# A change to a kernel

A Trainium2 kernel in raw Bass. Each change is traced through the code before it is run; then its result is given, and at the end why.

## The inputs

From the reference program:

~~~python
D_MODEL = 1024
BATCH = 1
SEQ = 512
DEPTH = 1
GROUP_HEADS = 4
HEAD_DIM = 64
GROUP_WIDTH = GROUP_HEADS * HEAD_DIM
N_GROUPS = 4
D_MIX = N_GROUPS * GROUP_WIDTH
IN_SIZES = (GROUP_WIDTH, GROUP_WIDTH, GROUP_WIDTH, GROUP_WIDTH, GROUP_HEADS, GROUP_HEADS, GROUP_WIDTH, GROUP_WIDTH, GROUP_WIDTH, GROUP_WIDTH, GROUP_WIDTH, GROUP_WIDTH, GROUP_WIDTH, GROUP_WIDTH, GROUP_WIDTH, GROUP_WIDTH)
N_IN = sum(IN_SIZES)
MLSTM_F_OFFSET = 4 * GROUP_WIDTH + GROUP_HEADS
MLSTM_CHUNK = 64
HGRN_CHUNK = 64
SCONV_WIDTH = 3
MOBA_BLOCK = 256
MOBA_TOPK = 3
MOBA_QCHUNK = 32
REL_BUCKETS = 32
REL_MAX_DIST = 128
N_MEM = 256
CROSS_HEADS = 4
CROSS_HEAD_DIM = 128
CROSS_WIDTH = CROSS_HEADS * CROSS_HEAD_DIM
D_FF = 2816
FFN_CONV_WIDTH = 3
RMS_EPS = 1e-6
NEG_BIG = -1e30
DEPTH_2 = 2
A_Q_HEADS = 8
A_KV_HEADS = 2
A_GROUP = A_Q_HEADS // A_KV_HEADS
A_WINDOW = 128
A_BLOCK = 128
B_HEADS = 8
GRID_W = 64
NA_KH = 8
NA_KW = 16
RET_HEADS = 8
RET_DK = D_MODEL // RET_HEADS
RET_CHUNK = 128
def setup_inputs(seed=0):
    out = dict(first_inputs(seed))
    for name, value in second_inputs(seed + 1).items():
        if name != "x":
            out[name + "_2"] = value
    return out
def setup_inputs(seed=0):
    import zlib
    import numpy as np
    out = dict(_drawn_inputs(seed))
    spreads = {}
    factors = {'mlstm_norm': 3.037,
     'hgrn_norm': 2.92,
     'ffn_conv_b': 8.0,
     'attn_norm_e_2': 8.0,
     'q_norm_a_2': 8.0,
     'k_norm_a_2': 8.0,
     'sink_a_2': 6.083,
     'q_norm_b_2': 8.0,
     'k_norm_b_2': 8.0,
     'rpb_b_2': 8.0,
     'ret_norm_o_2': 4.645,
     'ret_gn_o_2': 8.0,
     'mlp_norm_2': 3.254}
    for name, (base, spread) in spreads.items():
        noise = np.random.default_rng([zlib.crc32(name.encode()), seed]).standard_normal(out[name].shape)
        drawn = base * np.exp(spread * noise) if base else spread * noise
        out[name] = jnp.asarray(drawn.astype(out[name].dtype))
    for name, factor in factors.items():
        out[name] = (out[name] * factor).astype(out[name].dtype)
    return out
~~~

## The kernel

This version passes the check below. Parts that the changes do not touch are left out, as marked.

~~~python
from contextlib import ExitStack
import numpy as np
import concourse.bass as bass
from concourse import mybir
F32 = mybir.dt.float32
F32R = mybir.dt.float32r
U32 = mybir.dt.uint32
ALU = mybir.AluOpType
ACT = mybir.ActivationFunctionType
AX_X = mybir.AxisListType.X
AX_XY = mybir.AxisListType.XY
P = 128
D = 1024
KT = D // P
N = 512
T = N // P
M = 256
HD = 64
G = 256
# ... lines 20 to 49 left out
ODD_HEADS = (range(0, RH // 2 + 1), range(RH // 2 + 1, RH))
# ... lines 51 to 53 left out
FIRST = {}
_n = 0
for _name, _count in ORDER:
    FIRST[_name] = _n
# ... lines 58 to 68 stand in the diff
                  ("norm_cross_post", 8), ("norm_ffn_pre", 8), ("norm_ffn_post", 8), ("attn_norm_e_2", 8),
                  ("mlp0", 8), ("ret_norm_o_2", 8), ("mlp1", 8), ("b_in", 28), ("b_gates", 1),
                  ("mlstm_norm", 2), ("hgrn_norm", 2), ("hgrn_lb", 2), ("sconv_w", 6),
# ... lines 72 to 76 left out
NSTAT = 16
LEVELS = (64, 32, 16, 8, 4, 2, 1)
CCOL = {}
# ... lines 80 to 82 left out
    CCOL[_name] = _c
    _c += _w
CONSTS = _c
# ... lines 86 to 101 left out
    for n, half in enumerate(LEVELS):
# ... lines 103 to 121 left out
def build(nc, x_in, mem_in, w_in, par_in, con_in, moba_in, alibi_in, na_in, dist_in, out):
    with ExitStack() as ctx:
        def sb(name, shape, dt=F32):
            return ctx.enter_context(nc.sbuf_tensor(name, shape, dt))
        def sem(name):
            return ctx.enter_context(nc.semaphore(name))
        gemm_ps = ctx.enter_context(nc.psum_tensor("gemm_ps", [P, 2, N], F32))
        score_ps = ctx.enter_context(nc.psum_tensor("score_ps", [P, 2, N], F32))
        turn_ps = ctx.enter_context(nc.psum_tensor("turn_ps", [P, 2, N], F32))
        out_ps = ctx.enter_context(nc.psum_tensor("out_ps", [P, 2, N], F32))
        x = sb("x", [P, KT, N])
        xh = sb("xh", [P, KT, N], F32R)
        xl = sb("xl", [P, KT, N], F32R)
        raw_at = nc.sbuf_base
        raw = sb("raw", [P, RING, KT * P])
        wl = nc.alloc_sbuf_tensor_at("wl", [P, RING, KT * P], F32R, offset=raw_at)
        wh = sb("wh", [P, RING, KT * P], F32R)
# ... lines 139 to 144 left out
        tmp = sb("tmp", [P, 2, N])
        ARENA = 43 * N
        arena_at = nc.sbuf_base
        arena = sb("arena", [P, ARENA])
        con = sb("con", [P, CONSTS])
        small = sb("small", [P, 64])
        eps = sb("eps", [P, 4])
        par = sb("par", [P, PARAMS])
        arena_r = nc.alloc_sbuf_tensor_at("arena_r", [P, ARENA], F32R, offset=arena_at)
        def region(first, blocks, dt=F32):
            a = (arena if dt is F32 else arena_r)[:, first * N:(first + blocks) * N]
            return a.rearrange("p (b n) -> p b n", n=N)
        def c_(name, w, p0=0, p1=P):
            return con[p0:p1, CCOL[name]:CCOL[name] + w]
        ident = c_("ident", P)
        ones = c_("ones", P)
        def p_(name, i, p0=0, p1=P):
            return par[p0:p1, PCOL[name] + i:PCOL[name] + i + 1]
        proj1 = region(0, W_IN_P)
        M_Q, M_K, M_V, M_O, C_B, C_C, C_H, A_Q, A_K, A_V, H_Q, H_F, H_I, H_G = range(0, W_IN_P, 2)
        edge = region(28, 4)
        conv_padded = arena[:, 24 * N:25 * N + 4]
        values1 = arena[:, 32 * N:34 * N].rearrange("p (t c) -> p t c", c=G)
        mixed = region(34, 2)
# ... lines 169 to 175 stand in the diff
        def diagonal(w):
            return y_all[:, w * 4 * N:w * 4 * N + 5 * N].rearrange("p (j c) -> p j c", c=N + P)[:, :, 0:P]
# ... lines 178 to 198 left out
        def later_unit(i):
            return FIRST["in"] + 1 + len(FIRST_BLOCKS) + i
# ... lines 201 to 208 left out
        def pair_items(kind):
            items = []
            for b in range(2 if kind == "moba" else 4):
                for t in range(T):
                    lo, hi = (0, t + 1) if kind == "moba" else (max(t - 1, 0), min(t + 2, T))
                    qs, ks = slice(t * P, (t + 1) * P), slice(lo * P, hi * P)
                    it = dict(nk=(hi - lo) * P, tile=t, group=b, last=t == T - 1, first=t == 0, turned=False, sink=None)
                    heads = [slice((2 * b + s) * HD, (2 * b + s + 1) * HD) for s in range(2)]
# ... lines 217 to 223 stand in the diff
                                  sink=par[:, PCOL["sink"] + 2 * b:PCOL["sink"] + 2 * b + 2],
                                  v=[[values_a[:, c, s * HD:(s + 1) * HD] for c in range(lo, hi)] for s in range(2)])
                    else:
                        it.update(q=proj2[:, E_BQ + b, qs], k=proj2[:, E_BK + b, ks], to=4 + b, turned=True,
                                  bias=[na_bias[t][:, 2 * b + s, :] for s in range(2)],
# ... lines 229 to 234 left out
        pair_turned = (tmp, sq)
        cross_q = region(4, 4)
# ... lines 237 to 246 stand in the diff
        constants_in = sem("constants_in")
        x_in_sem = [sem(f"x_in_{b}") for b in range(KT)]
        moba_table_in = sem("moba_table_in")
        memory_in = sem("memory_in")
        layer_tables_in = sem("layer_tables_in")
        distances_in = sem("distances_in")
        unit_in = [sem(f"unit_in{k}") for k in range(RING)]
        high_split = sem("high_split")
        unit_split = sem("unit_split")
        unit_done = sem("unit_done")
        emptied = sem("emptied")
        block_ready = sem("block_ready")
        high_made = sem("high_made")
        proj_raw = sem("proj_raw")
        proj_ready = sem("proj_ready")
        act_step = sem("act_step")
        dve_step = sem("dve_step")
        at_pe, at_act, at_dve = sem("at_pe"), sem("at_act"), sem("at_dve")
        rhs_ready = sem("rhs_ready")
        square_ready = sem("square_ready")
        square_made = sem("square_made")
        square_added = sem("square_added")
        square_used = sem("square_used")
        std_ready = sem("std_ready")
        rows_ready = sem("rows_ready")
        spread_ready = sem("spread_ready")
# ... lines 273 to 281 stand in the diff
        exp_ready = sem("exp_ready")
# ... lines 283 to 285 left out
        keys_ready = sem("keys_ready")
        item_done = sem("item_done")
        high_ready = sem("high_ready")
        group_used = sem("group_used")
        gate_arg = sem("gate_arg")
        gate_fun = sem("gate_fun")
        gate_rows = sem("gate_rows")
        bound_ready = sem("bound_ready")
        bound_used = sem("bound_used")
# ... lines 295 to 297 left out
        cols_ready = sem("cols_ready")
# ... lines 299 to 317 left out
            def take(s, by=1):
                taken[s] = taken.get(s, 0) + by
                eng.wait_ge(s, taken[s])
# ... lines 321 to 354 left out
        def _(pe):
            take, taken = counter(pe)
            meetings, blocks_split = [0], [0]
            def meet():
                meetings[0] += 1
                pe.drain().then_inc(at_pe, 1)
                pe.wait_ge(at_act, meetings[0])
                pe.wait_ge(at_dve, meetings[0])
# ... lines 363 to 412 left out
            def column_sum(b, width=N, bank=0):
                take(square_ready)
                pe.matmul(turn_ps[:, bank, 0:width], ones, sq[:, b % 2, 0:width], start=(b == 0),
                          stop=(b == KT - 1)).then_inc(square_used, 1)
# ... lines 417 to 425 left out
            def head_norm(nb):
                for b in range(nb):
                    take(square_ready)
                    w = CCOL["stat"] + NSTAT - 2 * b
                    pe.matmul(turn_ps[:, 0, :], con[:, w:w + P], sq[:, b % 2, :], start=(b == 0),
                              stop=(b == nb - 1)).then_inc(square_used, 1)
                spread(nb, roots)
# ... lines 433 to 441 left out
            def turn_values(blocks):
                for i, a in enumerate(blocks):
                    if i >= 2:
                        take(copied_v)
                    for t in range(a.shape[1] // P):
                        m = pe.transpose(turn_ps[:, i % 2, t * P:(t + 1) * P], a[:, t * P:(t + 1) * P], ident)
                    m.then_inc(turned_v, 1)
                take(copied_v, min(2, len(blocks)))
# ... lines 450 to 527 left out
            def fill(count=1):
                for _ in range(count):
# ... lines 530 to 559 stand in the diff
                            weighted(h, w, k, start=(k == 0), stop=(k == T - 1))
                            m = pe.matmul(turn_ps[0:4, 1, k * P:N], con[:, CCOL["col"] + 4 - h:CCOL["col"] + 8 - h],
                                          w[:, k * N + k * P:(k + 1) * N], start=(h == 0 and k == 0),
# ... lines 563 to 570 stand in the diff
                turn_values([proj1[:, H_I, :], proj1[:, H_I + 1, :]])
                fill(FILL_START - 1)
                for b in range(2):
                    take(level_ready)
                    q1, q2, q3 = level_kq[1][1], edge[:, 0, :], edge[:, 1, :]
                    for s in range(2):
                        r = slice(s * HD, (s + 1) * HD)
                        for j, i, q in ((0, 1, q1), (1, 2, q1), (2, 3, q1), (0, 2, q2), (1, 3, q2), (0, 3, q3)):
                            bank, col = (0, i * P) if j == 0 else (1, (i if j == 1 else 0) * P)
# ... lines 580 to 605 left out
            def retention(h, s):
# ... lines 607 to 643 left out
                elif s == 4:
                    take(square_added)
                    pe.matmul(turn_ps[:, 0, :], ones, sq[:, 0, :], start=True, stop=True).then_inc(square_used, 1)
                    take(square_made, 2)
            pe.wait_ge(inputs_in, 32)
# ... lines 649 to 666 stand in the diff
                if u >= 2:
                    column_sum(u - 2)
# ... lines 669 to 673 left out
            for n in range(FIRST["co"], FIRST["co"] + U_CO):
                pe.wait_ge(unit_split, n + 1)
                pe.wait_ge(emptied, n - 1)
# ... lines 677 to 682 left out
                last.then_inc(unit_done, 1)
# ... lines 684 to 781 left out
        def _(act):
            take, taken = counter(act)
            meetings, steps = [0], [0]
            def meet():
                meetings[0] += 1
                act.drain().then_inc(at_act, 1)
                act.wait_ge(at_pe, meetings[0])
                act.wait_ge(at_dve, meetings[0])
            def step(ins):
                steps[0] += 1
                ins.then_inc(act_step, 1)
                act.wait_ge(act_step, steps[0])
# ... lines 794 to 829 left out
            def finish_norm(dst, width=N, bank=0):
                take(square_used, 2)
                act.activation(dst, turn_ps[:, bank, 0:width], ACT.Sqrt, bias=eps[:, 0:1],
                               scale=1.0 / D).then_inc(std_ready, 1)
            def stored(n0):
                def ready(b):
                    raise_to(n0 + b + 3)
                    act.wait_ge(emptied, n0 + b + 1)
                return ready
# ... lines 839 to 844 left out
            def head_norm(src):
                squares(src, len(src))
                act.activation(roots, turn_ps[:, 0, :], ACT.Sqrt, bias=eps[:, 0:1],
                               scale=1.0 / HD).then_inc(std_ready, 1)
            def copy_values(dst, src=turn_ps):
                for i, o in enumerate(dst):
                    take(turned_v)
                    w = o.shape[1] * P
                    act.activation(o, src[:, i % 2, 0:w].rearrange("p (t c) -> p t c", c=P),
                                   ACT.Identity).then_inc(copied_v, 1)
# ... lines 855 to 880 left out
            def pair_attention(items, whole=False, between=lambda i: None, wide=False):
# ... lines 882 to 893 left out
                def copies(i, it):
# ... lines 895 to 897 left out
                    act.activation(pair_turned[i % 2][:, :, 0:it["nk"]], turn_ps[:, :, 0:it["nk"]],
                                   ACT.Identity).then_inc(probs_copied, 1)
                def outputs(i, it):
                    act.wait_ge(item_done, items0 + i + 1)
                    if whole:
                        act.activation(y[:, 5 + it["group"], :], out_ps[:, it["group"] % 2, :],
                                       ACT.Identity).then_inc(high_ready, 1)
# ... lines 905 to 909 left out
                    act.activation(o, a, ACT.Identity).then_inc(high_ready, 1)
                n = len(items)
                for i in range(n + 4):
# ... lines 913 to 918 left out
                    between(i)
# ... lines 920 to 956 stand in the diff
                    add_bias(n, b)
                take(gate_arg)
                act.activation(small[:, 18:20], small[:, 16:18], ACT.Exp).then_inc(gate_fun, 1)
                act.wait_ge(bias_added, 2)
                for b in range(2):
                    m = act.activation(proj1[:, H_F + b, :], proj1[:, H_F + b, :], ACT.Sigmoid)
                m.then_inc(gate_fun, 1)
# ... lines 964 to 966 left out
                m.then_inc(gate_fun, 1)
                for n, b in first[2:]:
                    add_bias(n, b)
                act.wait_ge(bias_added, len(first))
# ... lines 971 to 973 left out
                m.then_inc(gate_fun, 1)
                copy_values([values1[:, :, b * P:(b + 1) * P] for b in range(2)])
                take(gate_arg)
                for b in range(2):
# ... lines 978 to 987 left out
                    act.activation(edge[:, 2, :], edge[:, 3, :], ACT.Exp).then_inc(gate_fun, 1)
                    if b:
                        take(weights_used)
                    for s in range(2):
# ... lines 992 to 995 left out
                        act.activation(w[:, 2 * N + 3 * P:3 * N], turn_ps[:, 1, 0:P],
                                       ACT.Identity).then_inc(far_copied, 1)
                    for lev in range(len(LEVELS)):
                        if lev:
                            take(gate_arg)
                            act.activation(edge[:, 2, :], edge[:, 3, :], ACT.Exp).then_inc(gate_fun, 1)
                            raise_to(later_unit(FILL_START + len(FILL_LEVELS) * b + lev - 1) + 3)
                        if lev - 2 in FILL_LEVELS:
                            fill()
# ... lines 1005 to 1011 stand in the diff
            def high(j):
                take(tile_weighted)
                act.activation(ret_w[0][:, j, :], tmp[:, j % 2, :], ACT.Copy).then_inc(weights_high, 1)
# ... lines 1015 to 1050 left out
            def table_piece(to, src):
                act.dma_start(to, src).then_inc(layer_tables_in, 16)
            def gated():
                b = 0
                for p in range(len(FF1_PARTS)):
                    for i in range(FF1_PARTS[p]):
# ... lines 1057 to 1060 left out
                        act.activation(sq[:, b % 2, :], tmp[:, b % 2, :], ACT.Silu,
                                       bias=p_("ffn_conv_b", b)).then_inc(hidden_raw, 1)
# ... lines 1063 to 1069 left out
                if b == 2:
                    raise_to(0)
            prepare(x, "norm_mix_pre", xh, loaded)
# ... lines 1073 to 1095 stand in the diff
            copy_values([cross_v[:, :, b * P:(b + 1) * P] for b in range(4)])
            attention(cross_items())
            meet()
            def crossed(b):
                raise_to(FIRST["co"] + b // 2 + 3)
                act.wait_ge(emptied, FIRST["co"] + b // 2 + 1)
# ... lines 1102 to 1104 left out
            act.wait_ge(emptied, FIRST["fdown1"] + KT)
# ... lines 1106 to 1179 left out
        def _(dve):
            take, taken = counter(dve)
            meetings = [0]
            def meet():
                meetings[0] += 1
                dve.drain().then_inc(at_dve, 1)
                dve.wait_ge(at_pe, meetings[0])
                dve.wait_ge(at_act, meetings[0])
            def done(ins, s=dve_step):
                ins.then_inc(s, 1)
                take(s)
            def stt(o, a, scalar, b, op0, op1, s=dve_step):
                done(dve.scalar_tensor_tensor(out=o, in0=a, scalar=scalar, in1=b, op0=op0, op1=op1), s)
            def split(a, h, l, s=dve_step):
                done(dve.tensor_copy(h, a))
                done(dve.tensor_tensor(l, a, h.bitcast(F32), ALU.subtract), s)
            def low(src, gain, h, l, b, s=rhs_ready, width=N):
                take(high_made)
                stt(l[:, b, 0:width], src[:, b, 0:width], p_(gain, b), h[:, b, 0:width].bitcast(F32), ALU.mult,
                    ALU.subtract, s)
            def inverse(a=None):
                a = rstd[:, :] if a is None else a
                take(std_ready)
                done(dve.reciprocal(a, a))
# ... lines 1204 to 1208 left out
            def scaled(n, dst, s=None, rows=P, width=N, rs=None, factor=1.0, src=None, bank=None):
                dve.wait_ge(unit_done, n + 1)
                a = gemm_ps[0:rows, n % 2 if bank is None else bank, 0:width]
                r = (rstd if rs is None else rs)[0:rows, 0:width]
                if src is not None:
                    a, r = src(a), src(r)
                stt(dst, a, factor, r, ALU.mult, ALU.mult, emptied)
            def head_rows(rows=roots):
                take(std_ready)
                done(dve.reciprocal(rows, rows), rows_ready)
            def head_norm(blocks, gains):
                head_rows()
                for b, a in enumerate(blocks):
                    take(spread_ready)
                    stt(a, a, gains[b], score_ps[:, b % 2, :], ALU.mult, ALU.mult, spread_used)
            filled = [0]
            def fill(count=1):
# ... lines 1226 to 1241 stand in the diff
                    done(dve.tensor_tensor(square_sum, sq[:, 0, :], sq[:, 1, :], ALU.add), square_added)
                elif 1 < b < KT - 1:
                    done(dve.tensor_tensor(square_sum, square_sum, sq[:, b % 2, :], ALU.add), square_added)
            def store(n0, first, squared=False):
                for b in range(KT):
                    store_one(n0, b, first)
                    if squared:
                        add_square(b)
            def store_one(n0, b, first):
                dve.wait_ge(unit_done, n0 + b + 1)
                ps = gemm_ps[:, (n0 + b) % 2, :]
                if first:
                    done(dve.tensor_copy(y[:, b, :], ps), emptied)
                else:
                    done(dve.tensor_tensor(y[:, b, :], y[:, b, :], ps, ALU.add), emptied)
            def add(n0, gain=None, h=None, l=None):
                for b in range(KT):
                    dve.wait_ge(unit_done, n0 + b + 1)
                    done(dve.tensor_tensor(x[:, b, :], x[:, b, :], gemm_ps[:, (n0 + b) % 2, :], ALU.add), emptied)
# ... lines 1261 to 1269 stand in the diff
                    s = 8 * (i % 3)
                    if i >= 3:
# ... lines 1272 to 1282 left out
                    done(dve.tensor_tensor(xl[:, it["to"], :], out_ps[:, it["group"] % 2, :],
                                           xh[:, it["to"], :].bitcast(F32), ALU.subtract), group_used)
# ... lines 1285 to 1293 left out
            def pair_attention(items, between=lambda i: None, whole=False, wide=False):
# ... lines 1295 to 1330 left out
                for i in range(n + 4):
# ... lines 1332 to 1335 left out
                    if i >= 4 and items[i - 4]["last"]:
# ... lines 1337 to 1349 stand in the diff
                done(dve.tensor_copy(gate_g[r, :], gate_a[f, :]))
# ... lines 1351 to 1372 stand in the diff
                    w = weights[h % 2]
# ... lines 1374 to 1397 stand in the diff
                stt(o, u[:, 2:N + 2], w[2], o, ALU.mult, ALU.add, s)
            def hgrn():
                lb = par[:, PCOL["hgrn_lb"]:PCOL["hgrn_lb"] + 2]
                a, e, r = small[:, 16:18], small[:, 18:20], small[:, 20:22]
                first = [(FIRST["in"] + 1 + i, proj1[:, b, :]) for i, b in enumerate(FIRST_BLOCKS)]
# ... lines 1403 to 1411 left out
                for b in range(2):
                    f = proj1[:, H_F + b, :]
                    done(dve.tensor_scalar(f, f, r[:, b:b + 1], e[:, b:b + 1], ALU.mult, ALU.add),
# ... lines 1415 to 1421 stand in the diff
                done(dve.memset(reset.rearrange("p (t c) -> p t c", c=P)[:, :, 0:1], 0.0))
                take(gate_fun)
# ... lines 1424 to 1540 left out
            def gated():
# ... lines 1542 to 1544 left out
                for p in range(len(FF1_PARTS)):
                    for i in range(FF1_PARTS[p]):
# ... lines 1547 to 1550 left out
                        dve.wait_ge(unit_done, n + 2)
# ... lines 1552 to 1555 left out
                    if p:
                        store(FIRST[f"fdown{p - 1}"], p == 1)
# ... lines 1558 to 1593 stand in the diff
                if b < 7:
# ... lines 1595 to 1603 left out
            for i in range(U_CO):
                n = FIRST["co"] + i
                dve.wait_ge(unit_done, n + 1)
# ... lines 1607 to 1683 left out
def _blocks(w, nkt=KT, start=0):
    k, m = w.shape
    a = w[start * P:(start + nkt) * P].reshape(nkt, P, m // P, P).transpose(2, 1, 0, 3).reshape(m // P, P, nkt * P)
    return np.pad(a, ((0, 0), (0, 0), (0, KT * P - nkt * P)))
def _stream(inp):
    units = []
    w = inp["w_in"][0]
    cuts = np.cumsum([G] * 4 + [4, 4] + [G] * 10)
    cols = np.split(w, cuts[:-1], axis=1)
# ... lines 1693 to 1699 stand in the diff
    units.append(a.transpose(0, 2, 1, 3).reshape(U_CO, P, KT * P))
# ... lines 1701 to 1712 left out
    pair = np.array([0, 4, 1, 5, 2, 6, 3, 7])
# ... lines 1714 to 1720 left out
    for half in range(2):
        heads = []
# ... lines 1723 to 1748 left out
    for name, src in (("qa", "q_norm_a_2"), ("ka", "k_norm_a_2"), ("qb", "q_norm_b_2"), ("kb", "k_norm_b_2")):
# ... lines 1750 to 1767 left out
    for t, lo, hi in ((0, 0, 2), (1, 0, 3), (3, 2, 4)):
# ... lines 1769 to 1773 left out
        row = kr[None] - qr[:, None] + 7
# ... lines 1775 to 1800 left out
~~~

## The check

Each version is built for the chip and then run in the instruction-level simulator with its race detector on. The run must end, and the outputs must be finite and agree with the reference within bounds. A version can fail by a data race, a semaphore race, a deadlock, NaN or inf, wrong values, a read of memory that it has not written, or a refusal by the build. The simulator fills memory that was never written with NaN and refuses most reads of bytes that still belong to an earlier tile.

## Change 1, to the kernel above

~~~diff
--- before.py
+++ after.py
@@ -58,11 +58,13 @@
     _n += _count
 UNITS = _n
 RING = 4
-FILL_START, FILL_LEVELS, FILL_MLSTM = 3, (0, 1, 2, 3, 4, 5), 5
+FILL_START, FILL_LEVELS = 3, (0, 1, 2, 3, 4, 5)
 W_IN_P = 28
 FIRST_BLOCKS = (22, 23, 24, 25, 20, 21, 26, 27)
-LATER_BLOCKS = tuple(range(0, 20))
-assert FILL_START + 2 * len(FILL_LEVELS) + FILL_MLSTM == len(LATER_BLOCKS)
+LATER_BLOCKS = (0, 1, 2, 3, 4, 5, 14, 15, 16, 17, 18, 19, 6, 7, 10, 12, 8, 11, 13, 9)
+KEY_BLOCKS = (2, 3, 16, 17)
+BESIDE = {0: 15, 2: 16, 3: 17, 4: 18, 5: 19}
+assert FILL_START + 2 * len(FILL_LEVELS) + len(BESIDE) == len(LATER_BLOCKS)
 PCOL = {}
 _c = 0
 for _name, _w in (("norm_mix_pre", 8), ("norm_mix_post", 8), ("mem_norm", 8), ("norm_cross_pre", 8),
@@ -169,7 +171,15 @@
         mixed_m = region(41, 2)
         gates = arena[:, 36 * N:37 * N]
         gate_a, gate_b, gate_g = (arena[:, (37 + k) * N:(38 + k) * N] for k in range(3))
-        moba_bias = region(8, 4)
+        moba_bias = region(20, 4)
+        values_moba = arena[:, 4 * N:6 * N].rearrange("p (t c) -> p t c", c=G)
+        def bound(h, j):
+            w = N - j * P
+            if h % 2 == 0:
+                a = 28 * N + (0, 4 * P, 7 * P, 9 * P)[j]
+            else:
+                a = 42 * N if j == 0 else 28 * N + 10 * P + (0, 3 * P, 5 * P)[j - 1]
+            return arena[:, a:a + w]
         level_kq = ((tmp[:, 0, :], tmp[:, 1, :]), (sq[:, 0, :], sq[:, 1, :]))
         log_decay = region(40, 2)
         weights = (y_all[:, 0:4 * N], y_all[:, 4 * N:8 * N])
@@ -217,7 +227,7 @@
                     if kind == "moba":
                         it.update(q=proj1[:, A_Q + b, qs], k=proj1[:, A_K + b, ks], to=4 + b,
                                   bias=[moba_bias[:, 2 * b + s, (3 - t) * P:4 * P] for s in range(2)],
-                                  v=[[values1[:, c, r] for c in range(lo, hi)] for r in heads])
+                                  v=[[values_moba[:, c, r] for c in range(lo, hi)] for r in heads])
                     elif kind == "window":
                         it.update(q=proj2[:, E_AQ + b, qs], k=proj2[:, E_AK, ks], to=b,
                                   bias=[alibi[:, 2 * b + s, (lo - t + 1) * P:(hi - t + 1) * P] for s in range(2)],
@@ -237,10 +247,11 @@
         cross_k = arena[:, 28 * N:30 * N].rearrange("p (b m) -> p b m", m=M)
         cross_vf = arena[:, 30 * N:32 * N].rearrange("p (b m) -> p b m", m=M)
         cross_v = arena[:, 13 * N:15 * N].rearrange("p (t c) -> p t c", c=N)
-        mem_raw = arena[:, 20 * N:24 * N].rearrange("p (b m) -> p b m", m=M)
+        mem_raw = arena[:, 28 * N:32 * N].rearrange("p (b m) -> p b m", m=M)
         mem_h = arena_r[:, 36 * N:40 * N].rearrange("p (b m) -> p b m", m=M)
         mem_l = arena_r[:, 0:4 * N].rearrange("p (b m) -> p b m", m=M)
         mem_rstd = arena[:, 40 * N:40 * N + M]
+        mem_sq = tmp[:, 1, :].rearrange("p (s m) -> p s m", m=M)
         square_sum = tmp[:, 0, :]
         roots = y[:, 4, :]
         inputs_in = sem("inputs_in")
@@ -273,9 +284,11 @@
         spread_used = sem("spread_used")
         turned_v = sem("turned_v")
         bias_added = sem("bias_added")
-        conv_done = sem("conv_done")
         copied_v = sem("copied_v")
-        values_free = sem("values_free")
+        gate_logs = sem("gate_logs")
+        gate_sums = sem("gate_sums")
+        recurrence_copied = sem("recurrence_copied")
+        outputs_open = sem("outputs_open")
         scores_ready = sem("scores_ready")
         scores_used = sem("scores_used")
         logits_ready = sem("logits_ready")
@@ -530,30 +543,31 @@
                     unit(later_unit(filled[0]), xh, xl)
                     filled[0] += 1
             def mlstm():
-                turn_values([proj1[:, M_V, :], proj1[:, M_V + 1, :]])
-                fill()
                 take(gate_rows)
                 for t in range(T):
-                    m = pe.transpose(turn_ps[:, 0, 4 * t:4 * t + 4], gate_b[0:4, t * P:(t + 1) * P], ident[0:4, 0:4])
+                    m = pe.transpose(score_ps[:, 0, 4 * t:4 * t + 4], gate_b[0:4, t * P:(t + 1) * P], ident[0:4, 0:4])
                 m.then_inc(cols_turned, 1)
+                pe.wait_ge(bias_added, len(FIRST_BLOCKS) + 12)
+                turn_values([proj1[:, b, :] for b in (M_V, M_V + 1, A_V, A_V + 1)])
                 take(cols_ready)
                 take(gate_rows)
-                take(keys_ready, 2)
+                def limits(h):
+                    pe.matmul(turn_ps[:, 0, :], con[:, CCOL["row"] + h * P:CCOL["row"] + (h + 1) * P],
+                              gate_a, start=True, stop=True).then_inc(bound_ready, 1)
+                limits(0)
+                take(recurrence_copied)
                 for h in range(4):
                     w = weights[h % 2]
-                    kb = (M_K if h % 2 else M_V) + h // 2
-                    if h >= 1:
-                        take(bound_used)
-                    pe.matmul(turn_ps[:, 0, :], con[:, CCOL["row"] + h * P:CCOL["row"] + (h + 1) * P],
-                              gate_a, start=True, stop=True).then_inc(bound_ready, 1)
-                    if h < FILL_MLSTM - 1:
-                        fill()
+                    r = slice((h % 2) * HD, (h % 2 + 1) * HD)
+                    take(bound_used)
+                    if h < 3:
+                        limits(h + 1)
                     for j in range(T + 2):
                         if j < T:
                             if h > 0 or j >= 2:
                                 take(scores_used)
-                            pe.matmul(score_ps[:, j % 2, j * P:N], proj1[:, kb, j * P:(j + 1) * P],
-                                      proj1[:, M_Q + h // 2, j * P:N], start=True, stop=True).then_inc(scores_ready, 1)
+                            pe.matmul(score_ps[:, j % 2, j * P:N], proj1[r, M_K + h // 2, j * P:(j + 1) * P],
+                                      proj1[r, M_Q + h // 2, j * P:N], start=True, stop=True).then_inc(scores_ready, 1)
                         if j >= 2:
                             k = j - 2
                             take(weights_ready)
@@ -563,8 +577,39 @@
                                           stop=(h == 3 and k == T - 1), skip_group_check=True)
                     m.then_inc(weights_used, 1)
                 take(scores_used, 2)
-                take(bound_used)
-                spread(2, gate_b)
+            def spread_one(b, rows):
+                w = CCOL["pair"] + b * P
+                pe.matmul(gemm_ps[:, b % 2, :], con[:, w:w + P], rows, start=True, stop=True).then_inc(spread_ready, 1)
+            def mixer_stat(b):
+                take(square_ready)
+                w = CCOL["stat"] + NSTAT - 2 * b
+                pe.matmul(gemm_ps[:, 1, :], con[:, w:w + P], y[:, 6 + b % 2, :], start=(b == 0),
+                          stop=(b == 3)).then_inc(square_used, 1)
+            def finish_mixers(i):
+                if i == 1:
+                    pe.wait_ge(emptied, later_unit(BESIDE[0]) + 1)
+                    take(rows_ready)
+                    for b in range(2):
+                        spread_one(b, gate_b)
+                    take(recurrence_copied)
+                if i == 2:
+                    take(spread_used, 2)
+                if i in (2, 3):
+                    for b in (2 * (i - 2), 2 * (i - 2) + 1):
+                        mixer_stat(b)
+                if i in BESIDE:
+                    n = later_unit(BESIDE[i])
+                    pe.wait_ge(unit_split, n + 1)
+                    pe.wait_ge(emptied, n)
+                    products(n, KT, xh, xl, N, bank=0)
+                if i == 6:
+                    pe.wait_ge(emptied, later_unit(19) + 1)
+                    take(rows_ready)
+                if i in (6, 7):
+                    if i == 7:
+                        take(spread_used, 2)
+                    for b in (2 * (i - 6), 2 * (i - 6) + 1):
+                        spread_one(b, y[:, 8, :])
             def hgrn():
                 fill(1)
                 pe.wait_ge(bias_added, 4)
@@ -649,18 +694,36 @@
             meet()
             units(FIRST["in"], 1 + len(FIRST_BLOCKS), xh, xl, fresh=True, summing=True)
             hgrn()
-            meet()
             mlstm()
-            meet()
-            for kt in range(KT):
-                column_sum(kt, M, 1)
-            head_norm(4)
-            meet()
-            turn_values([proj1[:, A_V, :], proj1[:, A_V + 1, :]])
-            take(keys_ready)
-            pair_attention(pair_items("moba"), wide=True)
-            meet()
-            units(FIRST["mix"], KT, xh, xl)
+            pair_attention(pair_items("moba"), finish_mixers, wide=True)
+            take(spread_used, 2)
+            def memory_sum(b):
+                take(square_ready)
+                pe.matmul(turn_ps[:, 1, 0:M], ones, mem_sq[:, b % 2, :], start=(b == 0),
+                          stop=(b == KT - 1)).then_inc(square_used, 1)
+            mix = FIRST["mix"]
+            for u in range(KT):
+                pe.wait_ge(unit_split, mix + u + 1)
+                pe.wait_ge(emptied, mix + u - 1)
+                if u == 0:
+                    o = gemm_ps[:, mix % 2, :]
+                    order = (6, 7, 0, 1, 2, 3, 4, 5)
+                    for k, kt in enumerate(order):
+                        if kt < 4 or kt > 5:
+                            pe.wait_ge(rhs_ready, blocks_split[0] + k + 1)
+                        else:
+                            pe.wait_ge(group_used, kt - 3)
+                        w = slice(kt * P, (kt + 1) * P)
+                        pe.matmul(o, wh[:, mix % RING, w], xh[:, kt, :], start=(k == 0), stop=False)
+                        pe.matmul(o, wh[:, mix % RING, w], xl[:, kt, :], start=False, stop=False)
+                        m = pe.matmul(o, wl[:, mix % RING, w], xh[:, kt, :], start=False, stop=(k == KT - 1))
+                    m.then_inc(unit_done, 1)
+                    blocks_split[0] += 6
+                else:
+                    products(mix + u, KT, xh, xl, N)
+                if u < 4:
+                    memory_sum(2 * u)
+                    memory_sum(2 * u + 1)
             added_sum()
             for u in range(8):
                 unit(FIRST["memory"] + u, mem_h, mem_l, width=M)
@@ -920,37 +983,55 @@
                 taken[item_done] = items0 + n
             filled = [0]
             def add_bias(n, b):
+                key = b in KEY_BLOCKS
                 raise_to(n + 3)
                 act.wait_ge(emptied, n + 1)
-                act.activation(proj1[:, b, :], proj1[:, b, :], ACT.Identity,
-                               bias=p_("b_in", b)).then_inc(bias_added, 1)
+                act.activation(proj1[:, b, :], proj1[:, b, :], ACT.Identity, bias=p_("b_in", b),
+                               scale=HD ** -0.5 if key else 1.0).then_inc(bias_added, 1)
             def fill(count=1):
                 for _ in range(count):
                     add_bias(later_unit(filled[0]), LATER_BLOCKS[filled[0]])
                     filled[0] += 1
-            def mlstm():
+            def gate_logarithms():
                 f = slice(32, 36)
                 step(act.activation(gate_a[f, :], gates[f, :], ACT.Abs))
                 step(act.activation(gate_a[f, :], gate_a[f, :], ACT.Exp, scale=-1.0))
-                act.activation(gate_b[f, :], gate_a[f, :], ACT.Ln, bias=1.0).then_inc(gate_fun, 1)
-                copy_values([values1[:, :, b * P:(b + 1) * P] for b in range(2)])
-                act.drain().then_inc(values_free, 1)
-                fill()
+                act.activation(gate_b[f, :], gate_a[f, :], ACT.Ln, bias=1.0).then_inc(gate_logs, 1)
+            def mlstm():
                 take(cols_turned)
-                act.activation(small[:, 32:48], turn_ps[:, 0, 0:16], ACT.Identity).then_inc(cols_ready, 1)
-                take(gate_arg)
+                act.activation(small[:, 32:48], score_ps[:, 0, 0:16], ACT.Identity).then_inc(cols_ready, 1)
+                copy_values([v[:, :, b * P:(b + 1) * P] for v in (values1, values_moba) for b in range(2)])
+                take(gate_sums)
                 step(act.activation(gates[0:4, :], gates[0:4, :], ACT.Exp, scale=-1.0))
                 for h in range(4):
                     take(bound_used)
                     for j in range(T):
-                        m = act.activation(edge[:, j, j * P:N], edge[:, j, j * P:N], ACT.Exp)
+                        m = act.activation(bound(h, j), bound(h, j), ACT.Exp)
                     m.then_inc(gate_fun, 1)
-                    if h < FILL_MLSTM - 1:
-                        fill()
+                    if h == 1:
+                        act.wait_ge(bias_added, len(FIRST_BLOCKS) + 14)
+                        for b in range(2):
+                            m = act.activation(proj1[:, M_O + b, :], proj1[:, M_O + b, :], ACT.Sigmoid)
+                        m.then_inc(outputs_open, 1)
                 take(weights_used, 4)
                 act.activation(gate_g[0:4, :], turn_ps[0:4, 1, :], ACT.Abs).then_inc(gate_fun, 1)
                 for b in range(2):
-                    step(act.activation(proj1[:, M_O + b, :], proj1[:, M_O + b, :], ACT.Sigmoid))
+                    m = act.activation(mixed_m[:, b, :], out_ps[:, b, :], ACT.Identity)
+                m.then_inc(recurrence_copied, 1)
+                act.dma_start(arena[:, 28 * N:32 * N], mem_in).then_inc(memory_in, 16)
+            def finish_mixers(i):
+                if i == 2:
+                    take(square_used, 2)
+                    act.wait_ge(spread_used, 2)
+                if i in (0, 2):
+                    for b, m in enumerate((mixed, mixed_m)[i // 2][:, b, :] for b in range(2)):
+                        act.activation(y[:, 6 + b, :], m, ACT.Square).then_inc(square_ready, 1)
+                if i == 4:
+                    take(square_used, 2)
+                    act.activation(y[:, 8, :], gemm_ps[:, 1, :], ACT.Sqrt, bias=eps[:, 0:1],
+                                   scale=1.0 / HD).then_inc(std_ready, 1)
+                if i in BESIDE:
+                    add_bias(later_unit(BESIDE[i]), LATER_BLOCKS[BESIDE[i]])
             def hgrn():
                 first = [(FIRST["in"] + 1 + i, b) for i, b in enumerate(FIRST_BLOCKS)]
                 for n, b in first[0:2]:
@@ -1005,7 +1086,9 @@
                     fill(sum(lev in FILL_LEVELS for lev in (5, 6)))
                 take(weights_used)
                 for b in range(2):
-                    step(act.activation(mixed[:, b, :], out_ps[:, b, :], ACT.Identity))
+                    m = act.activation(mixed[:, b, :], out_ps[:, b, :], ACT.Identity)
+                m.then_inc(recurrence_copied, 1)
+                act.dma_start(arena[:, 20 * N:24 * N], moba_in).then_inc(moba_table_in, 16)
             def make_decay():
                 take(gate_arg)
                 act.activation(decay, decay, ACT.Exp).then_inc(gate_fun, 1)
@@ -1073,23 +1156,26 @@
             raise_to(3)
             act.wait_ge(emptied, FIRST["in"] + 1)
             act.activation(gates[0:HD, :], gates[0:HD, :], ACT.Identity, bias=p_("b_gates", 0, 0, HD))
+            gate_logarithms()
             hgrn()
-            meet()
-            act.dma_start(arena[:, 20 * N:24 * N], mem_in).then_inc(memory_in, 16)
             mlstm()
-            meet()
+            pair_attention(pair_items("moba"), between=finish_mixers, wide=True)
+            def memory_block(b):
+                act.activation(mem_h[:, b, :], mem_raw[:, b, :], ACT.Copy,
+                               scale=p_("mem_norm", b)).then_inc(high_made, 1)
+                if b >= 2:
+                    take(square_used)
+                act.activation(mem_sq[:, b % 2, :], mem_raw[:, b, :], ACT.Square).then_inc(square_ready, 1)
+            mixed_out = stored(FIRST["mix"])
+            def mixed_and_memory(b):
+                if b < 4:
+                    memory_block(2 * b)
+                    memory_block(2 * b + 1)
+                if b == 4:
+                    finish_norm(mem_rstd, M, 1)
+                mixed_out(b)
             act.wait_ge(memory_in, 16)
-            for b in range(KT):
-                high_and_square(mem_raw, "mem_norm", mem_h, b, width=M)
-            finish_norm(mem_rstd, M, 1)
-            head_norm([m[:, b, :] for m in (mixed, mixed_m) for b in range(2)])
-            take(conv_done)
-            act.dma_start(arena[:, 8 * N:12 * N], moba_in).then_inc(moba_table_in, 16)
-            meet()
-            copy_values([values1[:, :, b * P:(b + 1) * P] for b in range(2)])
-            pair_attention(pair_items("moba"), wide=True)
-            meet()
-            prepare(y, None, None, stored(FIRST["mix"]), added=True)
+            prepare(y, None, None, mixed_and_memory, added=True)
             prepare(x, "norm_cross_pre", xh, added_to(FIRST["memory"] + 3, 8))
             raise_to(FIRST["co"] + 2)
             meet()
@@ -1226,16 +1312,12 @@
                 for _ in range(count):
                     scaled(later_unit(filled[0]), proj1[:, LATER_BLOCKS[filled[0]], :])
                     filled[0] += 1
-            def mixers_out():
-                head_rows()
-                b = 0
-                for out, gain, gate in ((mixed, "hgrn_norm", H_G), (mixed_m, "mlstm_norm", M_O)):
-                    for i in range(2):
-                        take(spread_ready)
-                        stt(tmp[:, i, :], out[:, i, :], p_(gain, i), score_ps[:, b % 2, :], ALU.mult, ALU.mult,
-                            spread_used)
-                        done(dve.tensor_tensor(proj1[:, gate + i, :], tmp[:, i, :], proj1[:, gate + i, :], ALU.mult))
-                        b += 1
+            def mixer_out(b):
+                out, gain, gate = ((mixed, "hgrn_norm", H_G), (mixed_m, "mlstm_norm", M_O))[b // 2]
+                i = b % 2
+                take(spread_ready)
+                stt(out[:, i, :], out[:, i, :], p_(gain, i), gemm_ps[:, b % 2, :], ALU.mult, ALU.mult, spread_used)
+                done(dve.tensor_tensor(proj1[:, gate + i, :], out[:, i, :], proj1[:, gate + i, :], ALU.mult))
             def add_square(b):
                 take(square_made)
                 if b == 1:
@@ -1261,9 +1343,6 @@
                     if gain:
                         low(x, gain, h, l, b)
                         add_square(b)
-            def part_heads(k, other):
-                done(dve.tensor_scalar(other, k, c_("half", 2)[:, 0:1], None, ALU.mult))
-                done(dve.tensor_scalar(k, k, c_("half", 2)[:, 1:2], None, ALU.mult), keys_ready)
             def attention(items):
                 def logits(i, it):
                     take(scores_ready)
@@ -1337,13 +1416,11 @@
                         outputs(items[i - 4])
                     between(i)
                 take(probs_turned, 3)
-            def mlstm():
+            def gate_rows_made():
                 f, r = slice(32, 36), slice(0, 4)
                 one = edge[:, 0, :]
-                done(dve.memset(one, 1.0))
+                take(gate_logs)
                 done(dve.tensor_scalar(gate_g[f, :], gates[f, :], 0.0, None, ALU.min))
-                short_conv(0)
-                take(gate_fun)
                 done(dve.tensor_tensor(gate_g[f, :], gate_g[f, :], gate_b[f, :], ALU.subtract))
                 done(dve.tensor_tensor_scan(gate_a[f, :], one[f, :], gate_g[f, :], 0.0,
                                             ALU.mult, ALU.add))
@@ -1351,22 +1428,21 @@
                 done(dve.tensor_tensor(gate_b[r, :], gates[r, :], gate_g[r, :], ALU.subtract), gate_rows)
                 done(dve.tensor_tensor_scan(gate_a[r, :], one[r, :], gate_b[r, :], 0.0,
                                             ALU.mult, ALU.max))
-                done(dve.tensor_tensor(gates[r, :], gate_g[r, :], gate_a[r, :], ALU.add), gate_arg)
+                done(dve.tensor_tensor(gates[r, :], gate_g[r, :], gate_a[r, :], ALU.add), gate_sums)
                 done(dve.tensor_scalar(gate_a[r, :], gate_a[r, :], -1.0, None, ALU.mult), gate_rows)
-                take(values_free)
-                for b in range(2):
-                    part_heads(proj1[:, M_K + b, :], proj1[:, M_V + b, :])
-                short_conv(1)
-                fill()
+            def mlstm():
+                r = slice(0, 4)
                 take(cols_ready)
-                for h in range(4):
+                def limits(h):
                     take(bound_ready)
                     for j in range(T):
-                        m = dve.tensor_scalar(edge[:, j, j * P:N], turn_ps[:, 0, j * P:N],
+                        m = dve.tensor_scalar(bound(h, j), turn_ps[:, 0, j * P:N],
                                               small[:, 32 + 4 * j + h:33 + 4 * j + h], 0.0, ALU.add, ALU.min)
                     done(m, bound_used)
-                    if h < FILL_MLSTM - 1:
-                        fill()
+                limits(0)
+                for h in range(4):
+                    if h < 3:
+                        limits(h + 1)
                     take(gate_fun)
                     if h >= 2:
                         take(weights_used)
@@ -1374,24 +1450,19 @@
                     for j in range(T):
                         take(scores_ready)
                         done(dve.tensor_tensor(w[:, j * N + j * P:(j + 1) * N], score_ps[:, j % 2, j * P:N],
-                                               edge[:, j, j * P:N], ALU.mult), scores_used)
+                                               bound(h, j), ALU.mult), scores_used)
                         d = w[:, j * N + j * P:j * N + (j + 1) * P]
                         done(dve.tensor_tensor(d, d, c_("tri", P), ALU.mult), weights_ready)
                 take(weights_used, 2)
                 take(gate_fun)
                 done(dve.tensor_tensor(gate_g[r, :], gate_g[r, :], gates[r, :], ALU.max))
                 done(dve.reciprocal(gate_b[r, :], gate_g[r, :]), rows_ready)
-                for b in range(2):
-                    take(spread_ready)
-                    done(dve.tensor_copy(tmp[:, b, :], score_ps[:, b, :]), spread_used)
-                    done(dve.tensor_tensor(mixed_m[:, b, :], out_ps[:, b, :], tmp[:, b, :], ALU.mult))
             def short_conv(b):
                 u, t = conv_padded, log_decay[:, 0, :]
                 done(dve.memset(u[:, 0:2], 0.0))
                 done(dve.tensor_tensor(u[:, 2:N + 2], proj1[:, C_C + b, :], proj1[:, C_H + b, :], ALU.mult))
                 convolve(t, u, [p_("sconv_w", 2 * k + b) for k in range(3)])
-                done(dve.tensor_tensor(proj1[:, C_H + b, :], t, proj1[:, C_B + b, :], ALU.mult),
-                     conv_done if b else dve_step)
+                done(dve.tensor_tensor(proj1[:, C_H + b, :], t, proj1[:, C_B + b, :], ALU.mult))
             def convolve(o, u, w, s=dve_step):
                 done(dve.tensor_scalar(o, u[:, 0:N], w[0], None, ALU.mult))
                 stt(o, u[:, 1:N + 1], w[1], o, ALU.mult, ALU.add)
@@ -1415,7 +1486,8 @@
                          gate_arg if b else dve_step)
                 for n, o in first[2:4]:
                     scaled(n, o)
-                for w in (*weights, gate_a, gate_b):
+                gate_rows_made()
+                for w in weights:
                     done(dve.memset(w, 0.0))
                 reset = edge[:, 3, :]
                 done(dve.memset(reset, 1.0))
@@ -1558,36 +1630,60 @@
                 store(FIRST["fdown2"], False, squared=True)
             dve.memset(eps[:, 0:1], RMS_EPS)
             dve.memset(eps[:, 1:2], GN_EPS)
+            for w in (gate_a, gate_b):
+                done(dve.memset(w, 0.0))
+            done(dve.memset(edge[:, 0, :], 1.0))
             dve.wait_ge(inputs_in, 32)
+            for b in KEY_BLOCKS:
+                done(dve.tensor_scalar(p_("b_in", b), p_("b_in", b), HD ** -0.5, None, ALU.mult))
             meet()
             for b in range(KT):
                 low(x, "norm_mix_pre", xh, xl, b)
             inverse()
             scaled(FIRST["in"], gates[0:HD, :], rows=HD)
             hgrn()
-            meet()
             mlstm()
-            meet()
-            dve.wait_ge(memory_in, 16)
-            for b in range(KT):
-                low(mem_raw, "mem_norm", mem_h, mem_l, b, dve_step, M)
-            inverse(mem_rstd)
-            mixers_out()
-            meet()
             dve.wait_ge(moba_table_in, 16)
-            keys = proj1[:, A_K:A_K + 2, :]
-            done(dve.tensor_scalar(keys, keys, HD ** -0.5, None, ALU.mult), keys_ready)
+            def split_mixer(first, to):
+                for b in range(2):
+                    split(proj1[:, first + b, :], xh[:, to + b, :], xl[:, to + b, :], rhs_ready)
+            def finish_mixers(i):
+                if i in BESIDE:
+                    n = BESIDE[i]
+                    scaled(later_unit(n), proj1[:, LATER_BLOCKS[n], :], bank=0)
+                if i == 1:
+                    for b in range(2):
+                        take(spread_ready)
+                        done(dve.tensor_tensor(mixed_m[:, b, :], mixed_m[:, b, :], gemm_ps[:, b, :], ALU.mult),
+                             spread_used)
+                if i == 3:
+                    dve.wait_ge(bias_added, len(FIRST_BLOCKS) + 17)
+                    short_conv(0)
+                if i == 4:
+                    head_rows(y[:, 8, :])
+                if i == 6:
+                    for b in (0, 1):
+                        mixer_out(b)
+                if i == 7:
+                    take(outputs_open)
+                    for b in (2, 3):
+                        mixer_out(b)
+                    dve.wait_ge(bias_added, len(FIRST_BLOCKS) + 20)
+                    short_conv(1)
+                if i in (8, 9, 10):
+                    split_mixer(*((H_G, 6), (M_O, 0), (C_H, 2))[i - 8])
+            pair_attention(pair_items("moba"), finish_mixers, wide=True)
             def memory_scaled(u):
                 o = cross_k if u < 4 else cross_vf
                 scaled(FIRST["memory"] + u, o[:, u % 4, :], width=M, rs=mem_rstd)
-            def split_mixer(i):
-                if 2 <= i <= 7:
-                    b = i - 2
-                    to, src = ((0, M_O), (1, M_O + 1), (2, C_H), (3, C_H + 1), (6, H_G), (7, H_G + 1))[b]
-                    split(proj1[:, src, :], xh[:, to, :], xl[:, to, :])
-            pair_attention(pair_items("moba"), split_mixer, wide=True)
-            meet()
-            store(FIRST["mix"], True, squared=True)
+            for b in range(KT):
+                if b < 4:
+                    for m in (2 * b, 2 * b + 1):
+                        low(mem_raw, "mem_norm", mem_h, mem_l, m, dve_step, M)
+                if b == 5:
+                    inverse(mem_rstd)
+                store_one(FIRST["mix"], b, True)
+                add_square(b)
             inverse()
             memory_scaled(0)
             for b in range(KT):
@@ -1693,7 +1789,8 @@
     gates = np.zeros((D, P), w.dtype)
     gates[:, 0:4], gates[:, 32:36] = cols[4], cols[5]
     units.append(_blocks(gates))
-    units.append(_blocks(np.concatenate([cols[13], cols[14], cols[12], cols[15]] + cols[0:4] + cols[6:12], axis=1)))
+    proj = np.concatenate(cols[0:4] + cols[6:16], axis=1).reshape(D, W_IN_P, P)
+    units.append(_blocks(proj[:, FIRST_BLOCKS + LATER_BLOCKS].reshape(D, W_IN_P * P)))
     memory = _blocks(np.concatenate([inp["w_ck"][0], inp["w_cv"][0]], 1))
     units += [_blocks(inp["w_mix_out"][0]), memory, _blocks(inp["w_cq"][0])]
     a = _blocks(inp["w_co"][0], 4)[:, :, 0:4 * P].reshape(U_CO, 2, P, 4 * P)
~~~

### Trace

1. The diff, hunk by hunk.
 - Constants: `LATER_BLOCKS` is reordered, `KEY_BLOCKS` and `BESIDE` are new, and the fill total becomes 3 + 12 + 5 = 20.
 - Regions: `moba_bias` moves to arena blocks 20-23. `values_moba` lies on blocks 4-5. `bound(h, j)` lies on blocks 28-31 and 42. `mem_raw` moves to 28-31 and `mem_sq` lies on `tmp[:, 1]`.
 - Semaphores: `conv_done` and `values_free` go; `gate_logs`, `gate_sums`, `recurrence_copied` and `outputs_open` come.
 - PE: `mlstm` uses half-height key slices, column transposes go to `score_ps` bank 0, and limits go to `turn_ps` bank 0. `finish_mixers` uses `gemm_ps` beside MoBA. Several `meet()` calls go, and the mix units change.
 - ACT: `add_bias` scales keys, `gate_logarithms` is pulled out of `mlstm` and called before `hgrn`, and two DMAs move.
 - DVE: `gate_rows_made` moves into `hgrn`; memsets of `gate_a`, `gate_b` and `edge[:, 0]` move to the start; the bias of the key blocks is scaled; mixers and splits run beside MoBA.
 - Host: the columns of the projection weights are reordered.

2. Does the host order match the kernel's? `cols[0:4] + cols[6:16]` gives 14 pairs of blocks: 0-7 are M_Q to M_O, 8-13 are C, 14-19 are A, 20-27 are H. `FIRST_BLOCKS` begins 22, 23, 24, 25, 20, 21, which is cols 13, 14, 12 as in the old list. The 8 + 20 blocks cover 0 to 27 once. Matches.

3. Are the bias waits large enough? Position 10, 11 holds blocks 18, 19 (A_V), and PE waits for 8 + 12. Position 12, 13 holds 6, 7 (M_O), and ACT waits for 8 + 14. `short_conv(0)` reads blocks 10, 12, 8 at positions 14, 15, 16, and waits for 8 + 17. `short_conv(1)` reads 11, 13, 9 at positions 17, 18, 19, and waits for 8 + 20. All are covered.

4. Does `bound` overlap itself between neighbouring heads? An even head takes 28N + 0..4P, 4P..7P, 7P..9P and 9P..10P. An odd head takes block 42 for j = 0, then 10P..13P, 13P..15P and 15P..16P. Blocks 28-31 hold 16P, so the two are disjoint. Block 42 ends at 43N, the arena's end. `mixed_m[:, 1]` is also block 42, but ACT writes it after `take(weights_used, 4)`, by when DVE has consumed the last bounds. No clash.

5. `values_moba` lies on M_V. ACT's third copy waits for the third `turned_v`, which PE raises after transposing both M_V blocks. The old second key copy into M_V is removed together with `keys_ready`, and the removed `take(keys_ready, 2)` in PE goes with it. Closed by `take(turned_v)`.

6. Half-height matmuls: `proj1[r, M_K + h // 2, ...]` uses 64 rows at partition 0 or 64. Two row tiles of one tiling mode must not write the same PSUM bank and quadrant at one time. For h = 1, j = 0, PE takes `scores_used` before writing bank 0, and DVE raises it after reading. Every later j does likewise, so the two tiles never meet in one bank. The key factor now comes from `scale=HD ** -0.5` and from the bias scaled before the first `meet()`. Whether the old `"half"` constants held the same factor is in a left-out line.

7. Now the moved gate chain on ACT. The call site reads:
 `act.activation(gates[0:HD, :], gates[0:HD, :], ACT.Identity, bias=p_("b_gates", 0, 0, HD))`
 `gate_logarithms()`
 The first line carries no `then_inc` and is not wrapped in `step`. The first instruction in the function is `step(act.activation(gate_a[f, :], gates[f, :], ACT.Abs))` with f = 32..36. `HD` is 64, so rows 32-35 of `gates` are written by the first instruction and read by the very next one.

8. Is there a wait between the two? `step` issues the instruction, increments `act_step`, and only then waits on it; its wait follows Abs and does not precede it. `gate_logarithms` has no wait in front of Abs. The preceding `act.wait_ge(emptied, FIRST["in"] + 1)` orders DVE's write of `gates` before the bias, not the bias before Abs. Before the change, `hgrn()` and a `meet()` with `act.drain()` stood between this write and its reader in `mlstm`; both are gone from that path.

9. Does ACT's FIFO order close it? The queue is strict FIFO for issue, but the Trainium skill's VectorE page says that a same-engine read-after-write is not made safe by order, reports a ScalarE accumulator output read stale by the next op, and says AWS's compiler wants a semaphore there. Its ScalarE page measures that back-to-back ACTIVATEs overlap by about 93 ns. The kernel follows the same rule elsewhere: `act.wait_ge(bias_added, 2)` stands between `add_bias` and the Sigmoid on the same blocks, and `step` waits between Abs and Exp. So two accesses to rows 32-35 of `gates` are ordered by nothing, on every schedule.

10. Does DVE suffer as well? `gate_rows_made` takes `gate_logs`, raised by Ln, which follows two waits on ACT, so `gates` is older than that by FIFO completion. The early memsets of `gate_a` and `gate_b` are followed by DVE's `meet()`, so ACT's writes come after them.

11. Remaining places. In PE's `finish_mixers`, unit 15 writes bank 0 of `gemm_ps`; at i = 1 PE waits for `emptied` of that unit before `spread_one(0, ...)`. At i = 2 it takes two `spread_used` before unit 16 and the statistics in bank 1. At i = 6 it waits for unit 19's `emptied`; at i = 7 it takes two `spread_used` first. The memory DMA into blocks 28-31 follows the last `weights_used`. `recurrence_copied` rises once per recurrence and PE takes it twice. No hang shows in the printed lines.

12. Weighing: layouts, counts and bank use close. The one fault is the unordered write and read of `gates` between the bias activation and Abs on ACT. It is met early, before `hgrn`, and does not depend on timing. The forecast is a data race on the `gates` rows in SBUF, reported by the race detector.

Verdict before the run: it fails with a data race (chance of passing: 13 in 100).

### Result

The version failed with a data race.

~~~text
RaceCondition: Single-core race (core 0)
READ(arena) without proper synchronization with prior op WRITE(arena) which is Activation instruction #23, but this READ is only synchronized with Activation instructions through #19.
Prior Instruction I-9904 : ACT Activation wait:S[emptied]>=1 out=[dt.float32@arena_set+18432:[[22016, 64], [1, 512]]] in=[dt.float32@arena_set+18432:[[22016, 64], [1, 512]], dt.float32@par_set+116:[[261, 64], [1, 1]], 1, 0] func=ActivationFunctionType.Identity 
Current Instruction I-9905 : ACT Activation out=[dt.float32@arena_set+723456:[[22016, 4], [1, 512]]] in=[dt.float32@arena_set+722944:[[22016, 4], [1, 512]], 0, 1, 0] func=ActivationFunctionType.Abs  update:S[act_step]++1
~~~

## Trying a fix

Steps 7 to 9 found this. I-9904 is the bias Identity writing 64 rows of `gates`, Activation instruction #23; I-9905 is the Abs reading 4 of them, synchronized only through #19. Wrapping the Identity in `step` makes ACT wait. `mixed_m` on DVE at `i == 1` likewise shows no printed wait on ACT's copies.

~~~diff
--- before.py
+++ after.py
@@ -1156,5 +1156,5 @@
             raise_to(3)
             act.wait_ge(emptied, FIRST["in"] + 1)
-            act.activation(gates[0:HD, :], gates[0:HD, :], ACT.Identity, bias=p_("b_gates", 0, 0, HD))
+            step(act.activation(gates[0:HD, :], gates[0:HD, :], ACT.Identity, bias=p_("b_gates", 0, 0, HD)))
             gate_logarithms()
             hgrn()
@@ -1653,4 +1653,5 @@
                     scaled(later_unit(n), proj1[:, LATER_BLOCKS[n], :], bank=0)
                 if i == 1:
+                    dve.wait_ge(recurrence_copied, 2)
                     for b in range(2):
                         take(spread_ready)
~~~

`step` counts its own increments, so the Identity completes before Abs issues, and `gate_logs` then covers DVE's reads. ACT raises `recurrence_copied` twice, the second time before its MoBA loop, so DVE's wait for 2 can be met. No space is added. The remaining risk is a second fault hidden behind this early one, where removed `meet()` calls leave orders resting on left-out lines. A pass is somewhat likelier than not. Chance of passing: 69 in 100.

The patched version passed the check.

The pass confirms that `step(...)` cures the ordering of the bias and Abs in the simulator; the patched version was not run on a chip. It takes back none of the change's moves. The second hunk, `dve.wait_ge(recurrence_copied, 2)`, was not tested alone: it guards a suspicion about the left-out lines of `pair_attention`, and no run shows that it was needed.

## Why change 1 failed

What decides is that queue order on ScalarE does not order a read after a write. Something on ACT must make sure that the bias is complete before Abs, and nothing between the two did. The rule comes from the message and the code.

In the earlier kernel the Abs sat in `mlstm()`, behind `hgrn()` and a `meet()` whose `act.drain()` left the bias complete, though the bias raised no semaphore of its own.

Whether a chip would return stale values here is not run. The Trainium skill's VectorE page measured VectorE pairs and a ScalarE accumulator output, not two plain ACTIVATEs over 512 columns.

The trace in hindsight. Steps 7 to 9 decided it, and the message names exactly the pair they predicted.

Recounted: the `LATER_BLOCKS` positions, the `bound` offsets up to 16P and block 42, and the waits 8 + 12, 8 + 14, 8 + 17 and 8 + 20 agree with the code.

Step 6 leaves the old `"half"` constants open because their line is left out. The patched version's pass settles, for the simulator only, that the key factor gives values within bounds, and it raises no objection to the layouts, banks and waits of steps 2 to 6 and 11 or to the early memsets of step 10.

It does not test step 10's argument that `gates` is complete by FIFO order when DVE reads it, because the repair also makes ACT wait for the bias before Ln. Step 11 does not ask what orders DVE's read of `mixed_m` at `i == 1` after ACT's copies. The patched version adds a wait there, so its pass does not show whether the unpatched order was enough, nor whether the fault that step 12 calls the one fault was the only one.

To carry over. When a reader is moved up next to its writer on the same ScalarE queue, check that the writer is known to be complete before the reader, for example by a wait on its own semaphore, by a wait on a later compute instruction of that queue, or by a drain. A helper that waits only after its own instruction does not order that instruction's read after the write in front of it.
